# A change to a kernel

A Trainium2 kernel in raw Bass. Each change is traced through the code before it is run; then its result is given, and at the end why.

## The inputs

From the reference program:

~~~python
D_MODEL = 1024
BATCH = 1
SEQ = 256
DEPTH = 1
MLA_HEADS = 8
MLA_NOPE_DIM = 64
MLA_ROPE_DIM = 32
MLA_V_DIM = 64
MLA_Q_RANK = 256
MLA_KV_RANK = 128
MLA_WIDTH = MLA_HEADS * MLA_V_DIM
MOBA_HEADS = 8
MOBA_HEAD_DIM = 64
MOBA_WIDTH = MOBA_HEADS * MOBA_HEAD_DIM
MOBA_BLOCK = 256
MOBA_TOPK = 3
MOBA_Q_CHUNK = 16
ATTN_Q_BLOCK = 128
ROPE_THETA = 10000.0
EPS = 1e-6
N_BRANCHES = 2
IN_SIZES = (MLA_Q_RANK, MLA_KV_RANK, MLA_ROPE_DIM, MLA_WIDTH,
            MOBA_WIDTH, MOBA_WIDTH, MOBA_WIDTH, MOBA_WIDTH, N_BRANCHES * D_MODEL)
D_IN = MLA_Q_RANK + MLA_KV_RANK + MLA_ROPE_DIM + MLA_WIDTH + 4 * MOBA_WIDTH + N_BRANCHES * D_MODEL
DEPTH_2 = 2
N_MIXERS = 2
N_NSA_LAYERS = (DEPTH_2 + 1) // 2
N_DIFF_LAYERS = DEPTH_2 // 2
HEAD_DIM = 64
ROPE_DIM = HEAD_DIM // 4
ROPE_THETA_2 = 500000.0
NSA_HEADS = D_MODEL // HEAD_DIM
NSA_GROUPS = 4
NSA_HPG = NSA_HEADS // NSA_GROUPS
CMP_BLOCK = 32
CMP_STRIDE = 16
CMP_HIDDEN = 2 * HEAD_DIM
SEL_BLOCK = 64
SEL_TOPK = 16
def setup_inputs(seed=0):
    out = dict(first_inputs(seed))
    for name, value in second_inputs(seed + 1).items():
        if name != "x":
            out[name + "_2"] = value
    return out
def setup_inputs(seed=0):
    import zlib
    import numpy as np
    out = dict(_drawn_inputs(seed))
    spreads = {}
    factors = {'b_ada': 4.206,
     'g_post': 3.764,
     'g_q_lat': 8.0,
     'g_kv_lat': 4.502,
     'b_merge': 8.0,
     'ln_mix_g_2': 8.0,
     'ln_mlp_g_2': 2.907,
     'b_ada_2': 2.736,
     'nsa_b_gate_2': 8.0,
     'nsa_q_gain_2': 8.0,
     'nsa_k_gain_2': 8.0,
     'nsa_pe_k_2': 8.0,
     'nsa_pe_v_2': 3.619,
     'diff_q_gain_2': 8.0,
     'diff_k_gain_2': 8.0,
     'diff_lk1_2': 3.637,
     'diff_lq2_2': 8.0,
     'diff_lk2_2': 8.0,
     'diff_subln_g_2': 173.413}
    for name, (base, spread) in spreads.items():
        noise = np.random.default_rng([zlib.crc32(name.encode()), seed]).standard_normal(out[name].shape)
        drawn = base * np.exp(spread * noise) if base else spread * noise
        out[name] = __import__('jax').numpy.asarray(drawn.astype(out[name].dtype))
    for name, factor in factors.items():
        out[name] = (out[name] * factor).astype(out[name].dtype)
    return out
~~~

## The kernel

This version passes the check below. Parts that the changes do not touch are left out, as marked.

~~~python
from contextlib import ExitStack
import math
import numpy as np
import concourse.bass as bass
from concourse import mybir
from concourse.alu_op_type import AluOpType as ALU
ACT = mybir.ActivationFunctionType
AX = mybir.AxisListType
F32 = mybir.dt.float32
F32R = mybir.dt.float32r
I32 = mybir.dt.int32
P = 128
S = 256
M = S // P
D = 1024
# ... lines 16 to 18 left out
RING = 4
SLOT = 2048
PART = 1024
PARTS = 3
# ... lines 23 to 27 left out
DVE_JOBS = ("merge", "w_o_mla", "w_o_moba", "nsa_out", "diff_out", "mlp_out0", "mlp_out1")
class Plan:
    def __init__(self):
        self.chunks = []
        self.jobs = []
        self.parts = []
        self.last_part = []
        self.pair_at = {}
        self.works = {}
# ... lines 37 to 39 left out
        self.turned = {"act": 0, "dve": 0}
        self.turned_after = {}
        self.pt_of_unit = []
        self.copied = {"act": 0, "dve": 0}
        self.copied_after = {}
# ... lines 45 to 50 stand in the diff
    def pair(self, stage, weight, kt, c0, n, lhs="hT", lhs0=0, T=False, key=None):
        spec = dict(stage=stage, lhs=lhs, lhs0=lhs0, n=n, T=T, key=c0 if key is None else key, parts=[])
        for k0 in range(0, kt, 4):
            c = self.chunk(weight, k0, min(4, kt - k0), c0, n)
# ... lines 55 to 61 stand in the diff
        self.pair_at[(stage, spec["key"])] = len(self.last_part) - 1
    def work(self, stage, n, by="both"):
        self.works[stage] = self.n_works
        for i in range(n):
            w = self.n_works + i
            if by == "units":
                self.n_units += 1
                self.work_free.append(("probs_ready", self.n_units))
                continue
            who = ("act", "dve")[w % 2] if by == "both" else by
            self.turned[who] += 1
            self.work_free.append(("turned_" + who, self.turned[who]))
        self.n_works += n
        self.turned_after[stage] = dict(self.turned)
def make_plan():
    p = Plan()
    p.pair("lat", "w_in", DT, 0, 416)
    for i, name in enumerate(("q_mb", "k_mb", "v_mb")):
        p.pair(name, "w_in", DT, 928 + 512 * i, 512, key=0)
    for n0, n in ((0, 512), (512, 256)):
        p.pair("uq", "w_uq", 2, n0, n, lhs="latT")
    for n0 in (0, 512):
        p.pair("ukv", "w_ukv", 1, n0, 512, lhs="latT", lhs0=2)
    for name, c0 in (("z_mla", 416), ("z_mb", 2464)):
        p.pair(name, "w_in", DT, c0, 512, key=0)
    for i in range(4):
        p.pair("merge", "w_in", DT, 2976 + 512 * i, 512, key=512 * i)
    for name, lhs0 in (("w_o_mla", 0), ("w_o_moba", 4)):
        for n0 in (0, 512):
            p.pair(name, name, 4, n0, 512, lhs0=lhs0)
    for n0 in (0, 512):
        p.pair("w_out", "w_out", DT, n0, 512)
    for layer, (first, n_first, mix_out) in enumerate((("nsa_in", 2608, "nsa_out"), ("diff_in", 3072, "diff_out"))):
        for n0 in range(0, n_first, 512):
            p.pair(first, first, DT, n0, min(512, n_first - n0))
        if layer == 0:
            p.cmp_chunk = [p.chunk(w, 0, 16, 0, 128) for w in ("ck1", "cv1")]
        for n0 in (0, 512):
            p.pair(mix_out, mix_out, DT, n0, 512)
        for f in range(8):
            p.pair("mlp_in%d" % layer, "mlp_in%d" % layer, DT, 512 * f, 512, T=True)
        for n0 in (0, 512):
            p.pair("mlp_out%d" % layer, "mlp_out%d" % layer, 32, n0, 512, lhs="hidT")
    for stage, n, by in (
            ("cols", 1, "dve"), ("x0", 4, "act"), ("latT", 2, "dve"), ("mbqT", 2, "both"), ("mbkT", 2, "both"),
            ("mb", 8, "units"), ("mlaT", 8, "both"), ("mla", 8, "units"), ("uT", 4, "dve"), ("yT", 4, "dve"),
            ("x1", 4, "act"), ("cmpin", 4, "dve"), ("hid", 2, "dve"), ("kv_cmp", 2, "dve"), ("kcT", 1, "dve"),
# ... lines 109 to 119 left out
    for job in p.jobs:
        who = job["by"] = "dve" if job["stage"] in DVE_JOBS else "act"
        p.copied[who] += 1
        p.job_free.append(("copied_" + who, p.copied[who]))
# ... lines 124 to 131 stand in the diff
    def spread(pieces, a, b):
        halves = [2 * n + h for n in pieces for h in range(2)]
        for i, h in enumerate(halves):
            p.half_after[h] = a + i * (b - a) // len(halves)
    def first_part(stage, key=0):
# ... lines 137 to 143 stand in the diff
    p.piece_sum = {}
    for n in range(4, 30):
        p.piece_sum.setdefault(p.half_after[2 * n + 1] + 2, []).append(n)
    last_of = {c: q for q, (c, _, _, _) in enumerate(p.parts)}
    after = {}
    for h in range(8, 60):
        taken = p.half_after.get(h - ADA_RING, 0)
        fit = [c for c in sorted(last_of) if c - RING in last_of and last_of[c - RING] <= p.half_after[h] + PARTS]
        late = [c for c in fit if last_of[c - RING] >= taken + PARTS]
        after.setdefault(late[0] if late else max(fit, default=0), []).append(h)
    at, moved = 0, {}
    for h in range(8, 60):
        at = max(at, next(c for c, hs in after.items() if h in hs))
        moved.setdefault(at, []).append(h)
    after = moved
    p.loads = [("ada", h) for h in range(8)]
    for c in range(len(p.chunks)):
        p.loads.append(("w", c))
        p.loads += [("ada", h) for h in after.get(c, [])]
    return p
def build(nc, t_in, out):
    plan = make_plan()
    jobs, works = plan.jobs, plan.works
    with ExitStack() as ctx:
# ... lines 168 to 173 left out
        sem = Named()
        bank = [ctx.enter_context(nc.psum_tensor("bank%d" % i, [P, 512], F32)) for i in range(8)]
        ring = sb("ring", [P, RING, SLOT])
        high = sb("weight_high", [P, PARTS, PART], F32R)
        low = sb("weight_low", [P, PARTS, PART], F32R)
# ... lines 179 to 181 left out
        hT = [sb("hT_" + part, [P, DT, S], F32R) for part in ("high", "low")]
# ... lines 183 to 190 left out
        hidT = [over("hidT_" + part, [P, 32, S], 32 * S * i) for i, part in enumerate(("high", "low"))]
        latT = [over("latT_" + part, [P, 3, S], A_ACT + (18 + 3 * i) * S) for i, part in enumerate(("high", "low"))]
        scrA = sb("scratch_a", [P, M, D])
        gate = sb("gates", [P, 3, D])
# ... lines 195 to 208 left out
        tiny = sb("tiny", [P, 880])
        pos_i = sb("pos_i", [P, 2, M], I32)
# ... lines 211 to 220 left out
        q_gain, k_gain = tiny[:, 0:64], tiny[:, 64:256].rearrange("p (a d) -> p a d", d=64)
        dq_gain, dk_gain, sub_gain = tiny[:, 256:320], tiny[:, 320:384], tiny[:, 384:512]
        b_gate, lqk = tiny[:, 512:560], tiny[:, 560:816].rearrange("p (a d) -> p a d", d=64)
        inv_freq = tiny[:, 816:872]
# ... lines 225 to 227 left out
        lat = act[:, 0:832].rearrange("p (m n) -> p m n", m=M)
# ... lines 229 to 231 left out
        merge = act[:, 2880:6976].rearrange("p (m n) -> p m n", m=M)
        qk_mb = act[:, 6976:9024].rearrange("p (a m n) -> p a m n", a=2, m=M)
        y_rows = act[:, 6976:9024].rearrange("p (m n) -> p m n", m=M)
        v_mb = scrA[:, 1, :].rearrange("p (m h d) -> p m h d", m=M, h=8)
        qT_mb, kT_mb = qk[:, 0:4, :], qk[:, 4:8, :]
        qT_mla, kT_mla = qk[:, 8:16, :], qk[:, 16:24, :]
        b_merge = scrB
# ... lines 239 to 249 left out
        hid = small[:, 0:120].rearrange("p (a n) -> p a n", a=2)
# ... lines 251 to 254 left out
        w_c2 = sb("w_c2", [P, 2, 64])
# ... lines 256 to 268 left out
        def part_words(q):
            c, k, nk, _ = plan.parts[q]
            n = plan.chunks[c][4]
            return ring[:, c % RING, k * n:(k + nk) * n], nk * n
        weights = {k: t_in[k][0].rearrange("(t p) n -> p t n", p=P) for k in
                   ("w_in", "w_uq", "w_ukv", "w_o_mla", "w_o_moba", "w_out", "w_ada")}
        for name, src, i in (("nsa_in", "nsa_w_in_2", 0), ("nsa_out", "nsa_w_out_2", 0), ("diff_in", "diff_w_in_2", 0),
# ... lines 276 to 278 left out
            weights[name] = t_in[src][i].rearrange("(t p) n -> p t n", p=P)
        ada2 = [t_in["w_ada_2"][i].rearrange("(t p) n -> p t n", p=P) for i in range(2)]
# ... lines 281 to 289 left out
        def piece_use(n):
            if n < 6:
                part, half = n // 2, n % 2
                return ("gate", 0, 512 * half) if part == 2 else ("col", 0, part, 4 * half, C_BADA + 4 * n)
            layer, q = (n - 6) // 12, (n - 6) % 12
            part, half = q // 2, q % 2
            if part in (2, 5):
                return "gate", (1 + 2 * layer + part // 5) % 3, 512 * half
# ... lines 298 to 308 left out
        def spread(ap, shape):
            return ap.to_broadcast(shape)
        def turned(eng, stage):
            for who in ("act", "dve"):
                eng.wait_ge(sem["turned_" + who], plan.turned_after[stage][who])
        def copied(eng, stage):
            for who in ("act", "dve"):
                if plan.copied_after[stage][who]:
                    eng.wait_ge(sem["copied_" + who], plan.copied_after[stage][who])
        pair_of = [p for p, q in enumerate(plan.last_part) for _ in range(q - (plan.last_part[p - 1] if p else -1))]
        def stage_parts(stage):
            return [q for q, p in enumerate(pair_of) if jobs[2 * p]["stage"] == stage]
        def beside_parts(name, step):
            parts = {"mb": stage_parts("z_mla") + stage_parts("z_mb"), "mla": stage_parts("merge")}.get(name, [])
            per = -(-len(parts) // 10)
            mine = parts[per * step:per * (step + 1)]
# ... lines 325 to 328 left out
        def _(sp):
            r = 0
            for src in (t_in["c"][0], t_in["c_2"][0], t_in["g_pre"][0], t_in["b_ada"][0, 0:2048],
                        t_in["ln_mix_g_2"].rearrange("a n -> (a n)"), t_in["ln_mlp_g_2"].rearrange("a n -> (a n)"),
                        t_in["g_q_lat"][0], t_in["g_kv_lat"][0]):
                n = src.shape[0] // P
                sp.dma_start(vec_rows[r:r + n, :], src.rearrange("(r n) -> r n", n=P)).then_inc(sem["rows_in"], 16)
                r += n
            for name in ("nsa_pe_k_2", "nsa_pe_v_2"):
                sp.dma_start(vec_rows[r:r + 16, :], t_in[name][0].rearrange("(r a) d -> r (a d)", a=2))\
                    .then_inc(sem["rows_in"], 16)
                r += 16
            for layer in range(2):
                for half_ in range(2):
                    q = 32 * layer + 16 * half_
                    sp.dma_start(vec_rows2[q:q + 16, :], t_in["b_ada_2"][layer, 3072 * half_:3072 * half_ + 2048]
                                .rearrange("(r n) -> r n", n=P)).then_inc(sem["rows_in"], 16)
            for kind, n in plan.loads:
# ... lines 347 to 354 stand in the diff
                    if n == 4:
                        sp.dma_start(x[:, :, :], t_in["x"][0].rearrange("(m p) n -> p m n", p=P))\
                            .then_inc(sem["x_in"], 16)
                    src, c0 = piece_source(n // 2)
                    if n >= ADA_FIRST + ADA_RING:
                        sp.wait_ge(sem["ada_used"], n - ADA_RING + 1)
                    k = 4 * (n % 2)
                    sp.dma_start(ada_slot(n), src[:, k:k + 4, c0:c0 + 512]).then_inc(sem[ada_arrived(n)[0]], 16)
            for m in range(M):
                sp.wait_ge(sem["x_done4"], m + 1)
                sp.dma_start(out[0, m * P:(m + 1) * P, :], x[:, m, :]).then_inc(sem["stored"], 16)
            sp.wait_ge(sem["stored"], 16 * M)
        @block.tensor
        def _(pe):
            def reduce_piece(n):
# ... lines 370 to 373 left out
                if use[0] == "gate":
# ... lines 375 to 380 left out
            def bank_for(j):
                if j >= 3:
                    name, value = plan.job_free[j - 3]
                    pe.wait_ge(sem[name], value)
                return bank[j % 3]
            def run_part(q):
                c, _, nk, k_w = plan.parts[q]
                p = pair_of[q]
# ... lines 389 to 395 stand in the diff
                    j = 2 * p + half
                    b = bank_for(j) if first else bank[j % 3]
                    for k in range(nk):
                        a = job["lhs0"] + k_w + k
                        begin, end = first and k == 0, last and k == nk - 1
                        if job["T"]:
                            for i in range(2):
                                f = (2 * half + i) * P
                                for s_, (w, v) in enumerate(((wh, ah), (wh, al), (wl, ah))):
# ... lines 405 to 407 left out
                        else:
                            t = slice(half * P, (half + 1) * P)
                            for s_, (v, w) in enumerate(((ah, wh), (ah, wl), (al, wh))):
                                mm = pe.matmul(b[:, 0:n], v[:, a, t], w[:, k, :],
                                               start=begin and s_ == 0, stop=end and s_ == 2)
                    if half == 0 and last:
# ... lines 414 to 420 left out
            def work_bank(w):
                if w >= 2:
                    name, value = plan.work_free[w - 2]
                    pe.wait_ge(sem[name], value)
                return bank[4 + w % 2]
            def turn(stage, src, n_tiles, ready=None, per=2, rows=P):
                for i in range(0, n_tiles, per):
                    w = works[stage] + i // per
                    b = work_bank(w)
                    for k in range(i, min(i + per, n_tiles)):
                        for m in range(M):
                            if ready is not None and m + (i > 0) * M < M and k == i:
                                pe.wait_ge(sem[ready], m + 1)
                            s = src(k, m)
                            o = (k - i) * S + m * P
                            mm = pe.transpose(b[0:s.shape[-1], o:o + P], s, ident[:, :])
                    mm.then_inc(sem["work_ready"], 1)
            def scores(name, i, q, kk):
                w = works[name] + i
                b = work_bank(w)
                pe.matmul(b[:, 0:P], q[:, 0:P], kk[:, 0:P], start=True, stop=True)
                pe.matmul(b[:, P:384], q[:, P:S], kk[:, 0:S], start=True, stop=True).then_inc(sem["work_ready"], 1)
# ... lines 443 to 482 left out
            pe.transpose(bank[4][:, 128:192], vec_rows2[:, :], ident[0:64, 0:64]).then_inc(sem["work_ready"], 1)
# ... lines 484 to 512 left out
            for a in range(2):
                pe.wait_ge(sem["u_ready"], a + 1)
                for i in range(2):
# ... lines 516 to 521 left out
                    mm.then_inc(sem["work_ready"], 1)
# ... lines 523 to 532 left out
            for a in range(2):
                pe.wait_ge(sem["kv_doubled"], 1)
                for i in range(2):
# ... lines 536 to 541 left out
                    mm.then_inc(sem["work_ready"], 1)
            for a in range(2):
                pe.wait_ge(sem["turned_dve"], plan.work_free[works["cmpin"] + 2 * a + 1][1])
                c = plan.cmp_chunk[a]
                pe.wait_ge(sem["chunk_in%d" % (c % RING)], 16 * (c // RING + 1))
# ... lines 547 to 553 left out
                mm.then_inc(sem["work_ready"], 1)
            pe.wait_ge(sem["turned_dve"], plan.work_free[works["hid"]][1])
            pe.wait_ge(sem["w_c2_in"], 32)
            b = work_bank(works["kv_cmp"])
            pe.matmul(b[0:60, 0:64], hid[:, 0, :], w_c2[:, 0, :], start=True, stop=True).then_inc(sem["work_ready"], 1)
# ... lines 559 to 563 left out
            mm.then_inc(sem["work_ready"], 1)
            pe.wait_ge(sem["k_cmp_ready"], 1)
            b = work_bank(works["kcT"])
            pe.transpose(b[:, 0:60], k_cmp2[0:60].rearrange("p a d -> p (a d)"), ident[0:60, 0:60])\
                .then_inc(sem["work_ready"], 1)
# ... lines 569 to 572 left out
            for m in range(M):
                for odd in range(2):
# ... lines 575 to 579 left out
                    mm.then_inc(sem["work_ready"], 1)
            for m in range(M):
# ... lines 582 to 585 left out
                mm.then_inc(sem["work_ready"], 1)
            for m in range(M):
                pe.wait_ge(sem["turned_act"], plan.work_free[works["cmpT"] + m][1])
                pe.wait_ge(sem["turned_dve"], plan.work_free[works["kv_cmp"] + 1][1])
                for f in range(2):
                    b = work_bank(works["cmpO"] + 2 * m + f)
                    pe.matmul(b[:, :], pcT[0:120, m, f, :], blockV[0:120, f].rearrange("p h d -> p (h d)"),
                              start=True, stop=True).then_inc(sem["work_ready"], 1)
# ... lines 594 to 630 left out
        def _(act_e):
# ... lines 632 to 634 left out
            def turn_out(stage, i, put):
                w = works[stage] + i
                if w % 2 == 0:
                    e.wait_ge(sem["work_ready"], w + 1)
# ... lines 639 to 644 left out
            def high_out(stage, i, dst, scale=1.0):
                w = works[stage] + i
                e.wait_ge(sem["work_ready"], w + 1)
# ... lines 648 to 657 left out
            def split_high(q):
# ... lines 659 to 661 left out
                e.wait_ge(sem["chunk_in%d" % (c % RING)], 16 * (c // RING + 1))
                if q >= PARTS:
                    e.wait_ge(sem["part_done"], q - PARTS + 1)
                src, n = part_words(q)
                e.activation(high[:, q % PARTS, 0:n], src, ACT.Copy).then_inc(sem["high_ready"], 1)
# ... lines 667 to 672 left out
            def follow_stage(stage):
                for q in stage_parts(stage):
                    follow(q)
            def norm_stage(i, ready):
# ... lines 677 to 685 left out
                for t in range(4):
                    w = works["x%d" % i] + t
                    e.wait_ge(sem["work_ready"], w + 1)
# ... lines 689 to 697 left out
            def take_job(j):
                job = jobs[j]
                if job["by"] != "act":
                    return
                name, value = plan.job_done[j]
                e.wait_ge(sem[name], value)
                b, m, c0, stage = bank[j % 3], job["half"], job["c0"], job["stage"]
                n = job.get("n")
                if stage == "lat":
                    ins = e.activation(lat[:, m, :], b[:, 0:416], ACT.Copy)
                elif stage in ("q_mb", "k_mb"):
                    ins = e.activation(qk_mb[:, int(stage == "k_mb"), m, :], b[:, :], ACT.Copy,
                                       scale=HEAD_SCALE if stage == "q_mb" else 1.0)
                elif stage == "v_mb":
                    ins = e.activation(v_mb[:, m, :, :].rearrange("p h d -> p (h d)"), b[:, :], ACT.Copy)
                elif stage == "uq":
                    ins = e.activation(q_up[:, m, c0:c0 + n], b[:, 0:n], ACT.Copy, scale=MLA_SCALE)
                elif stage == "ukv":
                    h0 = c0 // P
                    src = b[:, :].rearrange("p (h d) -> p h d", d=P)
                    dst = k_up[:, m, :].rearrange("p (h d) -> p h d", d=96)
                    e.activation(dst[:, h0:h0 + 4, 0:64], src[:, :, 0:64], ACT.Copy)
                    ins = e.activation(v_mla[:, m, h0:h0 + 4, :], src[:, :, 64:128], ACT.Copy)
                elif stage in ("z_mla", "z_mb"):
                    ins = e.activation(z[stage][:, m, :], b[:, :], ACT.Copy)
                elif stage == "w_out":
                    ins = e.activation(scrA[:, m, c0:c0 + n], b[:, 0:n], ACT.Copy)
                elif stage == "nsa_in":
                    ins = e.activation(nsa[:, m, c0:c0 + n], b[:, 0:n], ACT.Copy)
                elif stage == "diff_in":
# ... lines 728 to 739 left out
            def exps(name, i):
                u, w = plan.unit0[name] + i, works[name] + i
# ... lines 742 to 749 left out
            def attention(name, heads, comps=1):
                for i in range(heads + 2):
# ... lines 752 to 759 left out
                        e.wait_ge(sem["pt_ready"], t + 1)
                        if t >= 2:
                            e.wait_ge(sem["o_ready"], t - 1)
                        e.activation(probsT[:, t % 2, :], bank[6][:, 0:384], ACT.Copy).then_inc(sem["pt_taken"], 1)
# ... lines 764 to 776 stand in the diff
                e.activation(scrA[:, 0, 512 * m:512 * m + 256], lat[:, m, 0:256], ACT.Square, accum_out=ss[:, c:c + 1])\
                    .then_inc(sem["ss_lat"], 1)
                e.activation(scrA[:, 0, 512 * m + 256:512 * m + 384], lat[:, m, 256:384], ACT.Square, accum_out=ss[:, c + 2:c + 3])\
                    .then_inc(sem["ss_lat"], 1)
            follow_stage("q_mb")
            e.wait_ge(sem["angles"], 1)
            e.activation(cs[:, :, :, :], trig[:, :, :, :], ACT.Sin).then_inc(sem["cos_sin"], 1)
# ... lines 784 to 790 stand in the diff
            follow_stage("ukv")
            for name, dst in (("mbqT", qT_mb), ("mbkT", kT_mb)):
                for i in range(2):
                    turn_out(name, i, plain(dst))
            attention("mb", 8)
# ... lines 796 to 798 left out
            copied(e, "merge")
# ... lines 800 to 802 left out
            e.activation(merge[:, :, :].rearrange("p m n -> p (m n)"), merge[:, :, :].rearrange("p m n -> p (m n)"),
                         ACT.Sigmoid).then_inc(sem["merge_sig"], 1)
            high_tiles("uT")
            follow_stage("w_o_mla")
            follow_stage("w_o_moba")
            high_tiles("yT")
            follow_stage("w_out")
            copied(e, "w_out")
# ... lines 811 to 815 left out
            follow_stage("nsa_in")
            copied(e, "nsa_in")
            for m in range(M):
                e.activation(scrA[:, m, :], nsa[:, m, 0:D], ACT.Square).then_inc(sem["nsa_sq"], 1)
                src = nsa[:, m, 1536:2560].rearrange("p (a n) -> p a n", a=2)[:, :, 0:256]
                e.activation(act[:, 7264 + 512 * m:7776 + 512 * m].rearrange("p (a n) -> p a n", a=2), src,
# ... lines 822 to 824 left out
            for a in range(2):
                e.wait_ge(sem["work_ready"], works["hid"] + a + 1)
                if a:
                    e.wait_ge(sem["turned_dve"], plan.work_free[works["hid"]][1])
                e.activation(stat[:, 64:124], bank[4 + (works["hid"] + a) % 2][:, 0:60], ACT.Sigmoid)\
# ... lines 830 to 835 left out
            for m in range(M):
                w = works["cmpT"] + m
                e.wait_ge(sem["work_ready"], w + 1)
# ... lines 839 to 847 left out
            follow_stage("nsa_out")
            norm_stage(2, "x_done1")
            follow_stage("mlp_in0")
            follow_stage("mlp_out0")
            norm_stage(3, "x_done2")
            follow_stage("diff_in")
            copied(e, "diff_in")
# ... lines 855 to 857 left out
            for name, dst in (("dqT", dqT), ("dkT", dkT)):
                for i in range(4):
                    turn_out(name, i, plain(dst))
# ... lines 861 to 865 left out
            follow_stage("diff_out")
            norm_stage(4, "x_done3")
            follow_stage("mlp_in1")
            follow_stage("mlp_out1")
        @block.gpsimd
        def _(pool):
            e = pool
            chain = Chain(e, "pool_chain")
            chain(e.memset(ident[:, :], 0.0))
# ... lines 875 to 890 stand in the diff
                                  pattern=[[-1, P]], channel_multiplier=1))
            for buf, inside, outside in ((cmp_neg, 0.0, NEG), (cmp_keep, 1.0, 0.0)):
                chain(e.memset(buf[:, :, :], inside))
                chain(e.affine_select(out=buf[:, :, :], in_=buf[:, :, :], compare_op=ALU.is_ge, fill=outside,
                                      base=-31, pattern=[[P, M], [-16, 15]], channel_multiplier=1))
            chain(e.memset(own[:, :], 1.0))
            chain(e.affine_select(out=own[:, :], in_=own[:, :], compare_op=ALU.is_ge, fill=0.0, base=0,
                                  pattern=[[-15, 8]], channel_multiplier=1))
# ... lines 899 to 904 stand in the diff
                    chain(e.tensor_scalar(rstd[0:p, c:c + n], ss[0:p, c:c + n], 1.0 / elements, EPS, ALU.mult, ALU.add))
                for g, (c, n, _) in enumerate(groups):
# ... lines 907 to 921 stand in the diff
                for i in range(16 * layer, 16 * layer + 16):
                    f = 2 * (i % 16)
                    e.wait_ge(sem["hidden_high"], i + 1)
                    v = whole[:, i % 3, :]
                    chain(e.tensor_tensor(v, v, v, ALU.mult))
                    e.tensor_tensor(hidT[1][:, f:f + 2, :].rearrange("p a s -> p (a s)"), v,
                                    hidT[0][:, f:f + 2, :].bitcast(F32).rearrange("p a s -> p (a s)"), ALU.subtract)\
# ... lines 929 to 939 stand in the diff
            chain = Chain(e, "dve_chain")
            flat = lambda ap: ap
            e.wait_ge(sem["work_ready"], 1)
            e.tensor_copy(cols[:, 0:107], bank[4][:, 0:107])
# ... lines 944 to 947 left out
            def half_piece(h):
                n, c = h // 2, (0 if h < 12 else 8)
                name, value = ada_arrived(h)
                e.wait_ge(sem[name], value)
# ... lines 952 to 966 left out
            def piece_end(n):
# ... lines 968 to 973 left out
                else:
                    g = 0 if n < 6 else 1 + (n - 6) // 12 * 2 + ((n - 6) % 12) // 6
                    e.wait_ge(sem["gate_in%d" % g], 16)
                    dst = gate[:, use[1], use[2]:use[2] + 512]
                    e.tensor_tensor(dst, bank[3][:, :], dst, ALU.add).then_inc(sem["mod_taken"], 1)
                if n == 5:
                    e.wait_ge(sem["mod_taken"], 6)
                    e.wait_ge(sem["g_post_in"], 16)
                    e.tensor_tensor(gate[:, 0, :], gate[:, 0, :], gate[:, 2, :], ALU.mult).then_inc(sem["gg_ready"], 1)
            def turn_out(stage, i, put):
                w = works[stage] + i
                if w % 2 == 1:
                    e.wait_ge(sem["work_ready"], w + 1)
                    put(i, bank[5]).then_inc(sem["turned_dve"], 1)
            def plain(dst, rows=P):
                def put(i, b):
                    return e.tensor_copy(dst[0:rows, 2 * i:2 * i + 2, :].rearrange("p a s -> p (a s)"), b[0:rows, :])
# ... lines 991 to 999 left out
            def norm_stage(i):
# ... lines 1001 to 1006 left out
                if i == 0:
                    for q in range(PARTS):
                        split_low(q)
                for t in range(4):
                    w = works["x%d" % i] + t
# ... lines 1012 to 1014 left out
                    e.tensor_tensor(hT[1][:, 2 * t:2 * t + 2, :].rearrange("p a s -> p (a s)"), whole[:, t % 3, :],
                                    hT[0][:, 2 * t:2 * t + 2, :].bitcast(F32).rearrange("p a s -> p (a s)"),
                                    ALU.subtract).then_inc(sem["x_split"], 1)
            turned_low = [0]
            def low_out(stage, i, lows, highs, scale=None):
                w = works[stage] + i
# ... lines 1021 to 1023 left out
                for k, (lo, hi) in enumerate(zip(lows, highs)):
                    n = 512 if scale is None else S
                    src = b[:, k * n:(k + 1) * n]
                    if scale is None:
                        ins = e.tensor_tensor(lo, src, hi, ALU.subtract)
                    else:
                        ins = e.scalar_tensor_tensor(out=lo, in0=src, scalar=scale[:, k:k + 1], in1=hi, op0=ALU.mult,
                                                     op1=ALU.subtract)
                ins.then_inc(sem["turned_dve"], 1)
            def low_tiles(stage):
                for i in range(4):
                    flat2 = "p a s -> p (a s)"
# ... lines 1036 to 1047 stand in the diff
                    take_job(2 * p)
                    take_job(2 * p + 1)
                split_low(q + PARTS)
                for h, at in plan.half_after.items():
                    if at == q:
# ... lines 1053 to 1055 left out
            def follow_stage(stage):
                for q in stage_parts(stage):
                    follow(q)
            def rope(x1, x2, c, s, o1, o2, tmp):
# ... lines 1060 to 1063 left out
                e.tensor_tensor(o1, tmp[0], tmp[1], ALU.subtract)
# ... lines 1065 to 1067 left out
            def take_job(j):
                job = jobs[j]
                if job["by"] == "dve":
                    b, m, c0, stage = bank[j % 3], job["half"], job["c0"], job["stage"]
                    name, value = plan.job_done[j]
                    e.wait_ge(sem[name], value)
                    t = scrB[:, D + (j % 2) * 512:D + (j % 2) * 512 + 512]
                    if stage == "merge":
                        e.wait_ge(sem["b_merge_in"], 16)
                        e.tensor_tensor(merge[:, m, c0:c0 + 512], b[:, :], b_merge[:, c0:c0 + 512], ALU.add)\
                            .then_inc(sem["copied_dve"], 1)
                    elif stage == "w_o_mla":
                        e.wait_ge(sem["merge_sig"], 1)
                        e.tensor_tensor(y_rows[:, m, c0:c0 + 512], b[:, :], merge[:, m, c0:c0 + 512], ALU.mult)\
                            .then_inc(sem["copied_dve"], 1)
                    elif stage == "w_o_moba":
                        e.tensor_tensor(t, b[:, :], merge[:, m, D + c0:D + c0 + 512], ALU.mult)\
# ... lines 1085 to 1088 left out
                    else:
                        k = {"nsa_out": 1, "mlp_out0": 2, "diff_out": 3, "mlp_out1": 4}[stage]
                        g = gate[:, k % 3, c0:c0 + 512]
# ... lines 1092 to 1097 left out
            def maxima(name, i):
                u, w = plan.unit0[name] + i, works[name] + i
                b = bank[4 + w % 2]
                e.wait_ge(sem["work_ready"], w + 1)
# ... lines 1102 to 1107 left out
            def outputs(name, i):
# ... lines 1109 to 1124 left out
                if name in ("mb", "mla"):
                    dst = o_blk[:, int(name == "mb"), :, 64 * i:64 * i + 64]
                    e.tensor_tensor(dst, o, w, ALU.mult).then_inc(sem["o_taken"], 1)
                else:
# ... lines 1129 to 1131 left out
                    dst = scrA[:, :, 64 * i:64 * i + 64]
# ... lines 1133 to 1179 left out
            e.wait_ge(sem["tiny_in"], 16 * 13)
# ... lines 1181 to 1273 left out
            for m in range(M):
                gl = nsa[:, m, 2560:2608]
                e.tensor_tensor(gl, gl, b_gate, ALU.add).then_inc(sem["gl_biased"], 1)
# ... lines 1277 to 1284 left out
            for i in range(4):
                w = works["cmpin"] + i
                a, g0 = i // 2, 2 * (i % 2)
                e.wait_ge(sem["work_ready"], w + 1)
                for half_ in range(2):
                    lo = 64 * half_
                    src = bank[4 + w % 2][lo:lo + 64, :].rearrange("p (g i t c) -> p g i t c", g=2, i=16, c=2)[:, :, :, :, half_]
# ... lines 1292 to 1310 left out
            for f in range(2):
                src = hid[:, 1, 30 * f:30 * f + 30].rearrange("p (g c) -> p g c", g=2)
# ... lines 1313 to 1315 left out
            e.wait_ge(sem["work_ready"], w + 1)
# ... lines 1317 to 1322 left out
            e.wait_ge(sem["work_ready"], w + 1)
            for f in range(2):
                src = bank[4 + w % 2][0:120, 64 * f:64 * f + 64].unsqueeze(1).to_broadcast([120, 8, 64])
# ... lines 1326 to 1339 left out
            e.wait_ge(sem["work_ready"], w + 1)
# ... lines 1341 to 1345 left out
            for m in range(M):
                p3 = pc[:, m, :].rearrange("p (h c) -> p h c", c=15)
                for odd in range(2):
                    w = works["cmpS"] + 2 * m + odd
                    e.wait_ge(sem["work_ready"], w + 1)
# ... lines 1351 to 1386 left out
            for m in range(M):
                for f in range(2):
                    w = works["cmpO"] + 2 * m + f
                    e.wait_ge(sem["work_ready"], w + 1)
# ... lines 1391 to 1408 left out
            for m in range(M):
                for a in range(2):
                    e.wait_ge(sem["diff_sq"], 2 * m + a + 1)
                    src = scrA[:, m, :] if a == 0 else scrB[:, m * D:(m + 1) * D]
# ... lines 1413 to 1454 left out
def kernel(**inputs):
# ... lines 1456 to 1463 left out
    t_in = {name: nc.dram_tensor("in_" + name, a.shape, mybir.dt.from_np(a.dtype), kind="ExternalInput").ap()
# ... lines 1465 to 1469 left out
~~~

## The check

Each version is built for the chip and then run in the instruction-level simulator with its race detector on. The run must end, and the outputs must be finite and agree with the reference within bounds. A version can fail by a data race, a semaphore race, a deadlock, NaN or inf, wrong values, a read of memory that it has not written, or a refusal by the build. The simulator fills memory that was never written with NaN and refuses most reads of bytes that still belong to an earlier tile. The race detector takes semaphore waits and drains, with what follows from them, as order. Queue order serves between TensorE's matmuls and transposes, except in the row-tile case below; on another engine it does not order a compute instruction's write after an earlier compute instruction's read, whatever the distance. It also counts as data races, when nothing orders them, two engines on one PSUM bank and 32-partition quadrant, reads included; two matmuls from different row tiles of one tiling mode into one bank and quadrant; and two Pool instructions in which different Q7 cores both read or both write the same 16 partitions, the cores being counted from each operand's start partition. A wait on an engine's compute instruction covers its earlier compute instructions. Most reads of SBUF or PSUM bytes last written under another tensor's name are refused, padding included.

## Change 1, to the kernel above

~~~diff
--- before.py
+++ after.py
@@ -45,6 +45,7 @@
         self.job_free = []
         self.job_done = []
         self.chunk_free = {}
+        self.low_by, self.low_count = [], []
     def chunk(self, weight, k0, kt, c0, n):
         self.chunks.append((weight, k0, kt, c0, n))
         return len(self.chunks) - 1
@@ -55,7 +56,6 @@
             for k in range(0, min(4, kt - k0), 2):
                 spec["parts"].append(len(self.parts))
                 self.parts.append((c, k, min(2, min(4, kt - k0) - k), k0 + k))
-            self.chunk_free[c] = ("low_ready", len(self.parts))
         self.last_part.append(len(self.parts) - 1)
         for half in range(2):
             self.jobs.append(dict(spec, half=half, m=half, c0=spec["key"]))
@@ -124,8 +124,16 @@
         p.copied_after[job["stage"]] = dict(p.copied)
     for j in range(len(p.jobs)):
         p.job_done.append(("first_done", j // 2 + 1) if j % 2 == 0 else ("part_done", p.last_part[j // 2] + 1))
+    n_low = {"dve": 0, "pool": 0}
+    for q, (c, k, nk, k_w) in enumerate(p.parts):
+        stage = next(p.jobs[2 * i]["stage"] for i, last in enumerate(p.last_part) if q <= last)
+        who = "pool" if q % 2 and not stage.startswith("mlp_in") else "dve"
+        n_low[who] += 1
+        p.low_by.append(who)
+        p.low_count.append(n_low[who])
+        p.chunk_free.setdefault(c, {})["low_ready_" + who] = n_low[who]
     for a in range(2):
-        p.chunk_free[p.cmp_chunk[a]] = ("work_ready", p.works["hid"] + a + 1)
+        p.chunk_free[p.cmp_chunk[a]] = {"work_ready": p.works["hid"] + a + 1}
     p.pieces = [("w_ada", 0, 512 * i) for i in range(6)]
     for layer in range(2):
         p.pieces += [("w_ada_2", layer, 512 * i) for i in range(12)]
@@ -137,7 +145,7 @@
         q = p.pair_at[(stage, key)]
         return p.last_part[q - 1] + 1 if q else 0
     p.half_after = {}
-    spread(range(4, 14), 0, first_part("w_out"))
+    spread(range(4, 14), 5, first_part("w_out"))
     spread(range(14, 18), first_part("nsa_in"), first_part("nsa_out") - 4)
     spread(range(18, 26), first_part("mlp_in0"), first_part("diff_in") - 4)
     spread(range(26, 30), first_part("diff_in"), first_part("diff_out") - 4)
@@ -347,8 +355,8 @@
                 if kind == "w":
                     w, k0, kt, c0, cn = plan.chunks[n]
                     if n >= RING:
-                        name, value = plan.chunk_free[n - RING]
-                        sp.wait_ge(sem[name], value)
+                        for name, value in plan.chunk_free[n - RING].items():
+                            sp.wait_ge(sem[name], value)
                     sp.dma_start(slot(n), weights[w][:, k0:k0 + kt, c0:c0 + cn]).then_inc(
                         sem["chunk_in%d" % (n % RING)], 16)
                 else:
@@ -389,7 +397,7 @@
                 first, last = q == 0 or pair_of[q - 1] != p, q == plan.last_part[p]
                 job = jobs[2 * p]
                 n = job["n"]
-                pe.wait_ge(sem["low_ready"], q + 1)
+                pe.wait_ge(sem["low_ready_" + plan.low_by[q]], plan.low_count[q])
                 wh, wl = [buf[:, q % PARTS, 0:nk * n].rearrange("p (k n) -> p k n", k=nk) for buf in (high, low)]
                 ah, al = operand[job["lhs"]]
                 for half in range(2):
@@ -764,13 +772,9 @@
                     for q in two:
                         follow(q)
             norm_stage(0, "x_in")
+            follow_stage("lat")
             e.dma_start(gate[:, 2, :], t_in["g_post"][0].partition_broadcast(P)).then_inc(sem["g_post_in"], 16)
             e.dma_start(gate[:, 0, :], t_in["b_ada"][0, 2048:3072].partition_broadcast(P)).then_inc(sem["gate_in0"], 16)
-            e.dma_start(gate[:, 1, :], t_in["b_ada_2"][0, 2048:3072].partition_broadcast(P)).then_inc(sem["gate_in1"], 16)
-            e.dma_start(b_merge[:, :], t_in["b_merge"][0].partition_broadcast(P)).then_inc(sem["b_merge_in"], 16)
-            for a, name in enumerate(("nsa_w_ck2_2", "nsa_w_cv2_2")):
-                e.dma_start(w_c2[:, a, :], t_in[name][0]).then_inc(sem["w_c2_in"], 16)
-            follow_stage("lat")
             copied(e, "lat")
             for m in range(M):
                 c = SS["lat"] + m
@@ -784,7 +788,11 @@
             e.wait_ge(sem["lam_sums"], 1)
             e.activation(lam[:, 2:4], lam[:, 0:2], ACT.Exp).then_inc(sem["lam_exp"], 1)
             follow_stage("k_mb")
+            e.dma_start(b_merge[:, :], t_in["b_merge"][0].partition_broadcast(P)).then_inc(sem["b_merge_in"], 16)
             follow_stage("v_mb")
+            e.dma_start(gate[:, 1, :], t_in["b_ada_2"][0, 2048:3072].partition_broadcast(P)).then_inc(sem["gate_in1"], 16)
+            for a, name in enumerate(("nsa_w_ck2_2", "nsa_w_cv2_2")):
+                e.dma_start(w_c2[:, a, :], t_in[name][0]).then_inc(sem["w_c2_in"], 16)
             high_out("latT", 0, [latT[0][:, k, :] for k in range(2)], cols[:, C_GQ:C_GQ + 2])
             high_out("latT", 1, [latT[0][:, 2, :]], cols[:, C_GKV:C_GKV + 1])
             follow_stage("uq")
@@ -875,16 +883,6 @@
             chain(e.affine_select(out=ident[:, :], in_=ident[:, :], compare_op=ALU.not_equal, fill=1.0, base=0,
                                   pattern=[[-1, P]], channel_multiplier=1))
             e.memset(ones[:, :], 1.0).then_inc(sem["const_ready"], 1)
-            for o, name in enumerate(("positions", "positions_2")):
-                e.dma_start(pos_i[:, o, :], t_in[name][0].rearrange("(m p) -> p m", p=P),
-                            allow_slow_non_contiguous=True).then_inc(sem["tiny_in"], 16)
-            for dst, src in ((q_gain, t_in["nsa_q_gain_2"][0]), (tiny[:, 64:256], t_in["nsa_k_gain_2"].rearrange("l a d -> (l a d)")),
-                             (dq_gain, t_in["diff_q_gain_2"][0]), (dk_gain, t_in["diff_k_gain_2"][0]),
-                             (sub_gain, t_in["diff_subln_g_2"][0]), (b_gate, t_in["nsa_b_gate_2"][0]),
-                             (lqk[:, 0, :], t_in["diff_lq1_2"][0]), (lqk[:, 1, :], t_in["diff_lk1_2"][0]),
-                             (lqk[:, 2, :], t_in["diff_lq2_2"][0]), (lqk[:, 3, :], t_in["diff_lk2_2"][0]),
-                             (inv_freq, t_in["inv_freq"])):
-                e.dma_start(dst, src.partition_broadcast(P)).then_inc(sem["tiny_in"], 16)
             chain(e.memset(half_neg[:, :], -0.5))
             chain(e.memset(causal[:, :], 0.0))
             chain(e.affine_select(out=causal[:, :], in_=causal[:, :], compare_op=ALU.is_ge, fill=NEG, base=0,
@@ -899,6 +897,16 @@
             chain(e.affine_select(out=own[:, :], in_=own[:, :], compare_op=ALU.is_ge, fill=0.0, base=14,
                                   pattern=[[15, 8]], channel_multiplier=-1))
             e.memset(stat[:, 127:128], 0.0).then_inc(sem["masks_ready"], 1)
+            def split_low(q):
+                if q < len(plan.parts) and plan.low_by[q] == "pool":
+                    e.wait_ge(sem["high_ready"], q + 1)
+                    src, n = part_words(q)
+                    e.tensor_tensor(low[:, q % PARTS, 0:n], src, high[:, q % PARTS, 0:n].bitcast(F32), ALU.subtract)\
+                        .then_inc(sem["low_ready_pool"], 1)
+            def follow_stage(*stages):
+                for q in range(len(plan.parts)):
+                    if jobs[2 * pair_of[q]]["stage"] in stages:
+                        split_low(q + PARTS)
             def root(name, groups, count, p=P):
                 e.wait_ge(sem["ss_" + name], count)
                 for c, n, elements in groups:
@@ -907,15 +915,31 @@
                     e.tensor_tensor(rstd[0:p, c:c + n], rstd[0:p, c:c + n], half_neg[0:p, 0:n], ALU.pow)\
                         .then_inc(sem["rs_" + name], 1)
             root("x0", [(SS["x0"], 2, D)], 2)
+            for o, name in enumerate(("positions", "positions_2")):
+                e.dma_start(pos_i[:, o, :], t_in[name][0].rearrange("(m p) -> p m", p=P),
+                            allow_slow_non_contiguous=True).then_inc(sem["tiny_in"], 16)
+            for dst, src in ((q_gain, t_in["nsa_q_gain_2"][0]), (tiny[:, 64:256], t_in["nsa_k_gain_2"].rearrange("l a d -> (l a d)")),
+                             (dq_gain, t_in["diff_q_gain_2"][0]), (dk_gain, t_in["diff_k_gain_2"][0]),
+                             (sub_gain, t_in["diff_subln_g_2"][0]), (b_gate, t_in["nsa_b_gate_2"][0]),
+                             (lqk[:, 0, :], t_in["diff_lq1_2"][0]), (lqk[:, 1, :], t_in["diff_lk1_2"][0]),
+                             (lqk[:, 2, :], t_in["diff_lq2_2"][0]), (lqk[:, 3, :], t_in["diff_lk2_2"][0]),
+                             (inv_freq, t_in["inv_freq"])):
+                e.dma_start(dst, src.partition_broadcast(P)).then_inc(sem["tiny_in"], 16)
+            for q in range(PARTS):
+                split_low(q)
+            follow_stage("lat")
             root("lat", [(SS["lat"], 2, 256), (SS["lat"] + 2, 2, 128)], 4)
             e.wait_ge(sem["gg_ready"], 1)
             e.dma_start(gate[:, 2, :], t_in["b_ada_2"][0, 5120:6144].partition_broadcast(P)).then_inc(sem["gate_in2"], 16)
+            follow_stage("q_mb", "k_mb", "v_mb", "uq", "ukv", "z_mla", "z_mb", "merge", "w_o_mla", "w_o_moba", "w_out")
             root("y", [(SS["y"], 2, D)], 2)
             e.wait_ge(sem["x_done0"], 2)
             e.dma_start(gate[:, 0, :], t_in["b_ada_2"][1, 2048:3072].partition_broadcast(P)).then_inc(sem["gate_in3"], 16)
             root("x1", [(SS["x1"], 2, D)], 2)
+            follow_stage("nsa_in")
             root("nsa", [(SS["nsa"], 48, 64)], 4)
             root("kc", [(SS["kc"], 1, 64)], 1, 60)
+            follow_stage("nsa_out")
             e.wait_ge(sem["x_done1"], 2)
             e.dma_start(gate[:, 1, :], t_in["b_ada_2"][1, 5120:6144].partition_broadcast(P)).then_inc(sem["gate_in4"], 16)
             def square_hidden(layer):
@@ -929,11 +953,15 @@
                         .then_inc(sem["hidden"], 1)
             root("x2", [(SS["x2"], 2, D)], 2)
             square_hidden(0)
+            follow_stage("mlp_in0", "mlp_out0")
             root("x3", [(SS["x3"], 2, D)], 2)
+            follow_stage("diff_in")
             root("diff", [(SS["diff"], 64, 64)], 4)
             root("sub", [(SS["sub"], 16, P)], 2)
+            follow_stage("diff_out")
             root("x4", [(SS["x4"], 2, D)], 2)
             square_hidden(1)
+            follow_stage("mlp_in1", "mlp_out1")
         @block.vector
         def _(dve):
             e = dve
@@ -1036,12 +1064,12 @@
                     low_out(stage, i, [hT[1][:, 2 * i:2 * i + 2, :].rearrange(flat2)],
                             [hT[0][:, 2 * i:2 * i + 2, :].bitcast(F32).rearrange(flat2)])
             def split_low(q):
-                if q >= len(plan.parts):
+                if q >= len(plan.parts) or plan.low_by[q] != "dve":
                     return
                 e.wait_ge(sem["high_ready"], q + 1)
                 src, n = part_words(q)
                 e.tensor_tensor(low[:, q % PARTS, 0:n], src, high[:, q % PARTS, 0:n].bitcast(F32), ALU.subtract)\
-                    .then_inc(sem["low_ready"], 1)
+                    .then_inc(sem["low_ready_dve"], 1)
             def follow(q):
                 p = pair_of[q]
                 if q == plan.last_part[p]:
~~~

### Trace

1. Diff, in order.
- Plan: `low_by` and `low_count` are added, and `chunk_free` becomes a dict per chunk. Odd parts outside `mlp_in*` go to "pool", the rest to "dve". `cmp_chunk` entries become dicts.
- `spread(range(4, 14), 5, ...)` replaces a start of 0, which moves the ada halves 8..27.
- SP waits on each name in the chunk's dict (`low_ready_dve`, `low_ready_pool`, `work_ready`).
- PE waits on the part's own low semaphore.
- ACT: `follow_stage("lat")` moves ahead of the gate DMAs. The loads of `gate[:, 1]`, `b_merge` and `w_c2` move later.
- Pool: 13 small DMAs move behind `root("x0")`. `split_low` and `follow_stage` are added, and calls are placed between the existing `root` and `wait_ge` lines.
- DVE: `split_low` returns for Pool's parts and increments `low_ready_dve`.

2. Part numbers. With DT = D/P = 8, one full pair has chunks k0 = 0 and 4, each giving parts at k = 0 and 2, so 4 parts. lat has parts 0..3, q_mb 4..7, k_mb 8..11, v_mb 12..15. uq (kt 2) has 16, 17 and ukv (kt 1) has 18, 19. z_mla and z_mb have 20..27, merge 28..43, w_o_mla 44..47, w_o_moba 48..51. `first_part("w_out")` is 52.

3. Are the counts consistent? For q = 0..7, `low_by` is dve, pool, dve, pool, and so on. `low_count` for pool is 1, 2, 3, 4 at q = 1, 3, 5, 7; for dve it is 1, 2, 3, 4 at q = 0, 2, 4, 6. Each engine increments in its own part order, and PE waits on the matching count. Part 7 needs `low_ready_pool >= 4`. The counting itself is right.

4. Can SP refill a ring slot too early? Chunk 0 holds parts 0 and 1, so its dict is {low_ready_dve: 1, low_ready_pool: 1}. Both low splits wait for `high_ready` first, so ACT's read is covered as well. A ukv chunk has one part and one name. The cmp chunks have no parts, so the `work_ready` dict is the only entry. This closes.

5. Can Pool overwrite `low[:, q % PARTS]` while PE reads it? Part 3 reuses slot 0. Pool waits `high_ready >= 4`; ACT produced that only after `part_done >= 1`, that is, after PE finished part 0, which itself waited for the low split of part 0. Both WAR and WAW are ordered through `e.wait_ge(sem["part_done"], q - PARTS + 1)`.

6. Is the Pool operation legal? It is a `tensor_tensor` subtract with SBUF inputs `ring` and `high` and an SBUF output. No PSUM is involved, and the Trainium skill bars GpSimd from PSUM. Every core writes its own 16 partitions, and successive Pool splits use different slots. This closes.

7. How far does Pool get before its next foreign wait? After `root("x0")` and the DMAs, `for q in range(PARTS): split_low(q)` does part 1. `follow_stage("lat")` runs q = 0..3, that is `split_low` of 3, 4, 5, 6, and does parts 3 and 5. `low_ready_pool` is now 3. High part 5 needs `part_done >= 3` and PE has lows 0, 1, 2 by then, so this much proceeds.

8. `root("lat", ..., 4)` waits for `ss_lat` 4. ACT issues those squares after `copied(e, "lat")`, which needs PE through part 3. Lows 0..3 exist, so it arrives. The next Pool lines are `e.wait_ge(sem["gg_ready"], 1)`, then the gate DMA, and only then `follow_stage("q_mb", "k_mb", ...)`. That call's first trip is q = 4, `split_low(7)`. So the low of part 7 stands behind `gg_ready`.

9. Who raises `gg_ready`? DVE, in `piece_end(n)` with `if n == 5`, after `mod_taken` 6. Piece 5 consists of halves 10 and 11. Does DVE process those before it depends on part 7?

10. `half_after[h] = 5 + i * (52 - 5) // 20` with i = h - 8 gives h 8: 5, h 9: 5 + 47//20 = 7, h 10: 5 + 94//20 = 9, h 11: 5 + 141//20 = 12. A middle one, h 18, is 28, and the last, h 27, is 49. `piece_sum` puts the PE sum of piece 5 at 12 + 2 = 14. In DVE's `follow(q)` the line `split_low(q + PARTS)` precedes `for h, at in plan.half_after.items(): if at == q`. Half 10 therefore belongs to `follow(9)` and half 11 to `follow(12)`.

11. DVE by hand: `follow(4)` gives part 7, which is Pool's, so it returns. `follow(5)` splits part 8 with `high_ready >= 9`; ACT needs `part_done >= 6`, and parts 0..5 have their lows, so this passes. `follow(6)` gives part 9, which returns. `follow(7)` splits part 10 and waits `high_ready >= 11`.

12. ACT's `split_high(10)` waits `part_done >= 8`, which is PE finishing part 7. PE at part 7 waits `low_ready_pool >= 4`, but the count is 3. Pool would raise it only after `gg_ready`. DVE raises `gg_ready` only after `follow(9)` and `follow(12)`, and it is stopped in `follow(7)`. The cycle is Pool → DVE → ACT → PE → Pool.

13. Could another line break it? The first eight halves, loaded at the start, cover pieces 0..3 only, and halves from 8 on are tied to `half_after`. Some bodies of `piece_end` and `follow` are left out, but `n == 5` cannot be complete without half 11. PE's sum of piece 5, placed at about part 14, lies beyond part 7 as well. Before the change DVE made the low of part 7 itself, so Pool's wait on `gg_ready` held up only a gate load. Would the old start of 0 have mattered? Half 11 would fall at 3 * 52 // 20 = 7, with the sum at 9, still beyond part 7.

14. The remaining places, briefly. `gate_in0` is waited on before `gate[:, 0]` is read. `b_merge_in` is raised after k_mb, ahead of the merge jobs; `w_c2_in` is raised before the compression matmuls. The moved Pool DMAs all raise `tiny_in`, and DVE waits for 16 * 13. What DVE does around line 1179 is not printed, but those DMAs need only `ss_x0`, so they add no cycle with lat.

15. Weighing. The data order around `low`, `ring` and the counts holds. The Pool queue places the low of part 7 behind `gg_ready`, and `gg_ready` needs parts beyond 7. No timing avoids this, and it is met in the first weight stages, before any output. The forecast is a deadlock, with Pool at `gg_ready`, PE at part 7, ACT at `part_done` 8 and DVE at `high_ready` 11.

Verdict before the run: it deadlocks (chance of passing: 3 in 100).

### Result

The version deadlocked.

~~~text
DeadlockException: Deadlock detected!
simulate(): machine quiescent with 36 timeline(s) still parked — deadlock:
  core 0 I-6166: parked on SemWait { wait: SyncWait { sync_type: semaphore, id: 128, ant_name: Some("first_done"), wait_mode: sem_ge_imm, wait_value: Some(2), wait_reg: None }, receive_overhead_ns: 8 }
  core 0 I-676: parked on SemWait { wait: SyncWait { sync_type: semaphore, id: 115, ant_name: Some("low_ready_pool"), wait_mode: sem_ge_imm, wait_value: Some(4), wait_reg: None }, receive_overhead_ns: 29 }
  core 0 I-7815: parked on SemWait { wait: SyncWait { sync_type: semaphore, id: 198, ant_name: Some("gg_ready"), wait_mode: sem_ge_imm, 
~~~

## Trying a fix

Steps 8 to 12 found this fault. PE (I-676) is parked at `low_ready_pool` 4, the low of part 7, while Pool (I-7815) is parked at `gg_ready`. The message is cut there. Pool must make its lows through `w_out` before it waits for the gate.

~~~diff
--- before.py
+++ after.py
@@ -930,7 +930,7 @@
             follow_stage("lat")
             root("lat", [(SS["lat"], 2, 256), (SS["lat"] + 2, 2, 128)], 4)
+            follow_stage("q_mb", "k_mb", "v_mb", "uq", "ukv", "z_mla", "z_mb", "merge", "w_o_mla", "w_o_moba", "w_out")
             e.wait_ge(sem["gg_ready"], 1)
             e.dma_start(gate[:, 2, :], t_in["b_ada_2"][0, 5120:6144].partition_broadcast(P)).then_inc(sem["gate_in2"], 16)
-            follow_stage("q_mb", "k_mb", "v_mb", "uq", "ukv", "z_mla", "z_mb", "merge", "w_o_mla", "w_o_moba", "w_out")
             root("y", [(SS["y"], 2, D)], 2)
             e.wait_ge(sem["x_done0"], 2)
~~~

Pool now makes the low of part 7 without `gg_ready`, and DVE can reach halves 10 and 11. The gate load still follows `gg_ready`, so the old `gate[:, 2]` is read first. `gate_in2` is first needed by piece 16, whose halves 32 and 33 fall inside `nsa_in`, after `w_out`. Pool's last low there is part 61, which needs only `part_done` 59. The risk left is a data race or a further cycle in lines that are not printed. Chance of passing: 84 in 100.

The patched version passed the check.

The run confirms that the lows through `w_out` can stand before the `gg_ready` wait; the patched version was not run on a chip. The patch cures the cycle. "Pool must make its lows through `w_out`" is too strong: `gg_ready` needs nothing beyond the parts up to about 14 and the lows just ahead of them. Given up is an earlier issue of the `gate_in2` load. The printed `x_done0` and `x_done1` waits need no such move.

## Why change 1 failed

The ordering rule is from the code: each engine's queue meets its waits in program order, so a low made after a foreign wait needs that wait's signal too. Before the change DVE made every low, and none stood behind Pool's wait for `gg_ready`. A chip would hang too; the Trainium skill's page "Debugging Trainium Hangs" lists unsatisfiable semaphore waits as a cause (not run).

The trace in hindsight. The forecast was right. Steps 7 to 12 decided it. Step 15 places "ACT at `part_done` 8"; the message shows a wait for `first_done` 2, likely ACT's for job 2, met before `split_high(10)`. Step 13 says the old wait "held up only a gate load"; `root("y", ...)` and all later Pool work stood behind it too. Step 1 says that the new start moves the ada halves 8..27; halves 25 and 27 keep their places, 44 and 49. Nothing in the cycle rests on that. The stage lists and the values 5, 7, 9, 12, 28 and 49 recount correctly. The message settles the Pool and PE stops; DVE's stop at `high_ready` 11 stays likely. The left-out bodies of `follow` on ACT and `piece_end` were partly relied on. The patched version's pass agrees with the cycle that the trace drew.

To carry over. When work that other engines need moves onto a queue that already holds waits, list for each old wait which items of the new work come behind it, and check that its signal does not depend on any of them.
